# A change to a kernel

A Trainium2 kernel in Tile. Each change is traced through the code before it is run; then its result is given, and at the end why.

## The inputs

From the reference program:

~~~python
D_MODEL = 1024
BATCH = 1
SEQ = 256
DEPTH = 2
N_EVEN = (DEPTH + 1) // 2
N_ODD = DEPTH // 2
D_FF = 2816
NORM_EPS = 1e-6
ATTN_HEADS = 8
HEAD_DIM = 64
ATTN_WIDTH = ATTN_HEADS * HEAD_DIM
ROT_DIM = HEAD_DIM // 4
ROPE_THETA = 500000.0
MOBA_BLOCK = 256
MOBA_TOPK = 3
MOBA_Q_CHUNK = 32
LRU_WIDTH = 512
LRU_HEADS = 8
LRU_HEAD_DIM = LRU_WIDTH // LRU_HEADS
LRU_CONV = 4
LRU_C = 8.0
AB_IN = 3 * ATTN_WIDTH + 2 * LRU_WIDTH
AB_OUT = ATTN_WIDTH + LRU_WIDTH
SC_WIDTH = D_MODEL
SC_CONV = 3
D_MIX = D_MODEL
S5_WIDTH = D_MIX // 2
S5_GROUP_CH = 16
S5_GROUPS = S5_WIDTH // S5_GROUP_CH
S5_STATE = 64
S5_CHUNK = 128
GLA_WIDTH = D_MIX - S5_WIDTH
GLA_HEADS = 4
GLA_DK = GLA_WIDTH // 2
GLA_HEAD_K = GLA_DK // GLA_HEADS
GLA_HEAD_V = GLA_WIDTH // GLA_HEADS
GLA_GATE_RANK = 16
GLA_GATE_TAU = 16.0
GLA_CHUNK = 64
IN_SPLITS = (S5_WIDTH, S5_WIDTH + GLA_DK, S5_WIDTH + 2 * GLA_DK, S5_WIDTH + 2 * GLA_DK + GLA_WIDTH, S5_WIDTH + 2 * GLA_DK + 2 * GLA_WIDTH)
N_EXPERTS = 8
def setup_inputs(seed=0):
    out = dict(first_inputs(seed))
    for name, value in second_inputs(seed + 1).items():
        if name != "x":
            out[name + "_2"] = value
    return out
def setup_inputs(seed=0):
    import zlib
    import numpy as np
    out = dict(_drawn_inputs(seed))
    spreads = {}
    factors = {'lru_gate_a_b': 7.186,
     'lru_gate_x_b': 7.593,
     'mod_b_2': 3.749,
     's5_lam_re_2': 64.0,
     's5_lam_im_2': 29.344,
     's5_log_dt_2': 32.472,
     's5_b_re_2': 33.512,
     's5_b_im_2': 43.824,
     's5_c_re_2': 46.816,
     's5_c_im_2': 40.544,
     's5_b_glu_2': 51.32,
     'gla_b_alpha_2': 8.0,
     'gla_head_gain_2': 5.431,
     'moe_b_router_2': 4.804,
     'ln_ffn_b_2': 3.464}
    for name, (base, spread) in spreads.items():
        noise = np.random.default_rng([zlib.crc32(name.encode()), seed]).standard_normal(out[name].shape)
        drawn = base * np.exp(spread * noise) if base else spread * noise
        out[name] = jnp.asarray(drawn.astype(out[name].dtype))
    for name, factor in factors.items():
        out[name] = (out[name] * factor).astype(out[name].dtype)
    return out
~~~

## The kernel

This version passes the check below. Parts that the changes do not touch are left out, as marked.

~~~python
import math
from contextlib import ExitStack
import concourse.bass as bass
import concourse.tile as tile
from concourse import mybir
from concourse._compat import with_exitstack
from concourse.masks import make_identity
F32 = mybir.dt.float32
F32R = mybir.dt.float32r
I32 = mybir.dt.int32
BF16 = mybir.dt.bfloat16
AF = mybir.ActivationFunctionType
OP = mybir.AluOpType
AX = mybir.AxisListType
D = 1024
S = 256
KT = 8
DFF = 2816
# ... lines 19 to 23 left out
class Kern:
    def __init__(self, ctx, tc, I):
        self.tc, self.nc, self.I, self.ctx = tc, tc.nc, I, ctx
        p = lambda name, **kw: ctx.enter_context(tc.tile_pool(name=name, **kw))
        self.const = p("const", bufs=1)
        self.wp = p("weights", bufs=1)
        self.res = p("resid", bufs=1)
        self.act = p("act", bufs=1)
        self.small = p("small", bufs=4)
        self.prep = p("prep", bufs=1)
        self.dram = p("dram", bufs=1, space=bass.MemoryType.DRAM)
        self.ps = p("psum", bufs=1, space=bass.MemoryType.PSUM)
        nc = self.nc
        self.later = []
        self.ready, self.hold, self.hold_for = {}, (), 0
        self.C = {}
        self.x = [self.res.tile([128, D], F32, name="x%d" % t) for t in range(2)]
        self.C["pre"] = self.const.tile([128, 2, 3, 8], F32, name="pre")
        nc.sync.dma_start(self.x[0], I["x"][0:128, :])
        nc.sync.dma_start(self.C["pre"], I["pre"])
        gate = [I["f1g"][0, c] for c in range(2)]
        self.ahead(gate[:1], 4)
        nc.sync.dma_start(self.x[1], I["x"][128:256, :])
        self.ahead(gate[1:], 2)
        self.ident = self.const.tile([128, 128], F32, name="ident")
        make_identity(nc, self.ident)
# ... lines 50 to 60 left out
    def mm(self):
        return self.ps.tile([128, 512], F32, name="mm", tag="mm", bufs=3)
    def tr(self):
        return self.ps.tile([128, 512], F32, name="tr", tag="tr", bufs=1)
    def f4(self, name, dt=F32, shape=(128, 4, S)):
        return self.act.tile(list(shape), dt, name=name, tag="f4", bufs=12)
    def f2(self, name, shape=(128, 512), dt=F32):
        return self.act.tile(list(shape), dt, name=name, tag="f2", bufs=9)
    def weights(self, src, split=True, cols=2048, parts=1):
# ... lines 70 to 73 left out
        raw = self.wp.tile([128, 2048], F32, name="raw", tag="raw", bufs=4)[:, :cols]
        n = cols // parts
        cuts = [slice(n * i, n * i + n) for i in range(parts)]
# ... lines 77 to 80 left out
        hi = self.wp.tile([128, 2048], F32R, name="whi", tag="whi", bufs=4)[:, :cols]
        lo = self.wp.tile([128, 2048], F32R, name="wlo", tag="wlo", bufs=4)[:, :cols]
        with ExitStack() as st:
            if self.hold_for:
                self.hold_for -= 1
                for ins in self.hold:
                    st.enter_context(tc.issue_after(ins.ins))
            for c in cuts:
                nc.scalar.activation(hi[:, c], raw[:, c], AF.Copy)
                nc.vector.tensor_tensor(lo[:, c], raw[:, c], hi[:, c], op=OP.subtract)
        return hi, lo
    def ahead(self, srcs, parts=1):
        for src in srcs:
            self.ready[(src.tensor.name, src.offset)] = self.weights(src, parts=parts)
    def mm3(self, out, a, b, start, stop, **kw):
        mm = self.nc.tensor.matmul
        mm(out, lhsT=a[0], rhs=b[0], start=start, stop=False, **kw)
        mm(out, lhsT=a[0], rhs=b[1], start=False, stop=False, **kw)
        mm(out, lhsT=a[1], rhs=b[0], start=False, stop=stop, **kw)
    def rsqrt(self, v, n=1, factor=1.0):
        nc = self.nc
        y = self.small.tile([128, 8, n], F32, name="rsq", tag="rsq%d" % n)
        it = self.small.tile([128, n], I32, name="rsi", tag="rsi%d" % n)
        nc.vector.tensor_scalar(it, v.bitcast(I32), 1, None, op0=OP.logical_shift_right)
        nc.vector.tensor_scalar(y[:, 0].bitcast(I32), it, -1, 0x5F3759DF, op0=OP.mult, op1=OP.add)
# ... lines 106 to 116 left out
    def urgent(self):
        return self.tc.high_priority(offset=400)
    def mean_square(self, src):
        junk = self.act.tile([128, 1024], BF16, name="junk", tag="junk", bufs=1)
        ss = self.small.tile([128, 2], F32, name="ss", tag="ss")
        for h in range(2):
            s = slice(512 * h, 512 * h + 512)
            self.nc.scalar.activation(junk[:, s], src[:, s], AF.Square, scale=1.0 / 32, accum_out=ss[:, h:h + 1])
        return ss
    def rms_scale(self, src):
        ss = self.mean_square(src)
# ... lines 128 to 135 stand in the diff
        return [[self.f4(n + str(h), F32R) for n in ("xth", "xtl")] for h in range(2)]
    def transposed(self, src, t, xt, gcols, bcols=None):
        nc = self.nc
        for half in range(2):
            p = self.tr()
            for i in range(4):
                k = 4 * half + i
                nc.tensor.transpose(p[:, 128 * i:128 * i + 128], src[:, 128 * k:128 * k + 128], self.ident)
            xg = self.f2("xg", (128, 4, 128))
            nc.vector.tensor_tensor(xg, p.rearrange("p (k s) -> p k s", k=4),
                                    gcols[:, 4 * half:4 * half + 4].unsqueeze(2).to_broadcast([128, 4, 128]),
                                    op=OP.mult)
            if bcols is not None:
                nc.vector.tensor_tensor(xg, xg, bcols[:, 4 * half:4 * half + 4].unsqueeze(2).to_broadcast([128, 4, 128]),
                                        op=OP.add)
            hi = xt[half][0][:, :, 128 * t:128 * t + 128]
            lo = xt[half][1][:, :, 128 * t:128 * t + 128]
            self.hold = (nc.scalar.activation(hi, xg, AF.Copy),
                         nc.vector.tensor_tensor(lo, xg, hi, op=OP.subtract))
        self.hold_for = 4
    def rows_times(self, xt, width, chunks, out, mid=None, apart=False):
        per = 2048 // width
        ps = [self.mm() for _ in range(2)]
        def one(t, c, w):
            for i in range(per):
                k = c * per + i
                cols = slice(i * width, (i + 1) * width)
                self.mm3(ps[t][:, :width], [x[:, k % 4, 128 * t:128 * t + 128] for x in xt[k // 4]],
                         (w[0][:, cols], w[1][:, cols]), k == 0, k == KT - 1)
        if apart:
            ws = [self.weights(ch) for ch in chunks]
            for t in range(2):
                for c, w in enumerate(ws):
                    one(t, c, w)
        else:
            for c, ch in enumerate(chunks):
# ... lines 172 to 174 left out
                if mid is not None and c == 0:
                    mid()
        with self.urgent():
            for t in range(2):
                out(t, ps[t][:, :width])
    def ffn(self, xt, scales, gate, up, down, dff, ahead=()):
        nc = self.nc
        accs = [self.acc() for _ in range(2)]
        blks = blocks_of(dff)
        span = lambda j: (KT * blks[j][0] // 2048, KT * blks[j][1] // 2048)
        def do_gate(j, mid=None):
            ci, n = span(j)
            sg = {}
            def put(t, p):
                sg[t] = self.f2("sg")[:, :blks[j][1]]
                nc.scalar.activation(sg[t], p, AF.Silu, scale=scales[t] if scales else 1.0)
            self.rows_times(xt, blks[j][1], [gate[ci + i] for i in range(n)], put, mid, apart=j == 0)
# ... lines 192 to 214 left out
        end = len(blks) - 1
# ... lines 216 to 229 left out
        lhs, src = todo[0]
# ... lines 231 to 235 left out
    def down(self, accs, units, first, last):
# ... lines 237 to 241 left out
        for t, h, u, i in order:
            lhs, w = units[u]
            cols = slice(1024 * i + 512 * h, 1024 * i + 512 * h + 512)
# ... lines 245 to 254 left out
    def out_proj(self, lhs, chunks, ahead=()):
        accs = [self.acc() for _ in range(2)]
        self.downs(accs, [(lhs[2 * c:2 * c + 2], ch) for c, ch in enumerate(chunks)], True, ahead)
        return accs
    def post_norm(self, accs, grow, factor, rows=None):
# ... lines 260 to 286 left out
    def cols_of(self, xt, chunks, out):
        ps = [self.mm() for _ in range(2)]
        for c, ch in enumerate(chunks):
            hi, lo = self.weights(ch)
            for b in range(4):
                o = ps[b // 2][:, 256 * (b % 2):256 * (b % 2) + 256]
                for i in range(4):
                    k = 4 * c + i
                    cols = slice(512 * i + 128 * b, 512 * i + 128 * b + 128)
# ... lines 296 to 300 left out
    def split_to(self, dst, src):
        return (self.nc.scalar.activation(dst[0], src, AF.Copy),
                self.nc.vector.tensor_tensor(dst[1], src, dst[0], op=OP.subtract))
# ... lines 304 to 321 left out
    def mixer_attn_lru(self, xt, scales, C, ahead=()):
        nc, I = self.nc, self.I
# ... lines 324 to 332 left out
        cols = C["lru"]
        gates = self.f4("gates", shape=(128, 2, 4, 128))
# ... lines 335 to 353 left out
        for w in range(2):
            for bb in range(2):
                p = self.mm()
                for b2 in range(2):
# ... lines 358 to 360 left out
                    nc.scalar.activation(ri[w][:, b], p[:, 256 * b2:256 * b2 + 256], AF.Tanh,
                                         bias=C["hbias"][:, 4 * w + b:4 * w + b + 1], scale=0.5)
# ... lines 363 to 406 left out
        accs = [self.acc() for _ in range(2)]
        for c in range(2):
            self.down(accs, [([[a[:, 2 * c + i] for a in rec] for i in range(2)], self.weights(I["abo"][2 + c]))], c == 0, False)
        with self.urgent():
            for hq in range(2):
                pt0 = [self.f2("pt0", (128, 2, S)) for _ in range(2)]
                pt1 = [self.f2("pt1", (128, 2, 128)) for _ in range(2)]
                for t in range(2):
                    w = 128 * (t + 1)
                    for s in range(2):
# ... lines 417 to 422 left out
                        sc = self.f2("sc", (128, 2, S))[:, :, :w]
# ... lines 424 to 426 left out
                        mx = self.small.tile([128, 2], F32, name="mx")
                        nc.vector.tensor_reduce(mx, sc, axis=AX.X, op=OP.max, negate=True)
                        sm = self.small.tile([128, 2], F32, name="sm")
# ... lines 430 to 457 left out
        self.hold_for = 2 + len(ahead)
# ... lines 459 to 472 left out
    def mixer_conv(self, xt, scales, C, ahead=()):
        nc, I = self.nc, self.I
# ... lines 475 to 477 left out
        for half in range(2):
# ... lines 479 to 500 left out
    def first_block(self, stages=None):
        nc, I, tc = self.nc, self.I, self.tc
        C = self.C
        C["rope"] = self.const.tile([128, 2, 32], F32, name="rope")
        nc.sync.dma_start(C["rope"], I["rope"])
        C["lru"] = self.const.tile([128, 32], F32, name="lru")
        nc.sync.dma_start(C["lru"], I["lru"])
        C["cconv"] = self.const.tile([128, 24], F32, name="cconv")
        nc.sync.dma_start(C["cconv"], I["cconv"])
        C["hbias"] = self.const.tile([128, 8], F32, name="hbias")
        nc.vector.tensor_scalar(C["hbias"], C["lru"][:, 20:28], 0.5, None, op0=OP.mult)
        C["causal"] = self.const.tile([128, 256], F32, name="causal")
        nc.vector.memset(C["causal"], 0.0)
        nc.gpsimd.affine_select(C["causal"][:, 128:256], C["causal"][:, 128:256], pattern=[[-1, 128]], base=0,
                                channel_multiplier=1, compare_op=OP.is_ge, fill=-1e30)
        for l in range(2):
            for part in range(3):
                if stages is not None and (l, part) not in stages:
                    continue
                grow = self.row(I["post"][l, part])
                after = {(0, 0): I["abi"][6:], (0, 1): I["f2g"][0], (0, 2): I["f1g"][1], (1, 0): I["cwi"][4:],
                         (1, 1): I["f2g"][1], (1, 2): I["win"][0]}[l, part]
                nxt = [after[c] for c in range(after.shape[0])][:2]
                xt = self.xt_tiles()
                with self.urgent():
                    for t in range(2):
                        self.transposed(self.x[t], t, xt, C["pre"][:, l, part])
                    scales = [self.rms_scale(self.x[t]) for t in range(2)]
                if part != 1:
                    n = 1 if part == 0 else 2
                    accs = self.ffn(xt, scales, I["f%dg" % n][l], I["f%du" % n][l], I["f%dd" % n][l], DFF,
                                    nxt)
                    self.post_norm(accs, grow, 0.5)
                elif l == 0:
                    self.post_norm(self.mixer_attn_lru(xt, scales, C, nxt), grow, 1.0)
                else:
                    self.post_norm(self.mixer_conv(xt, scales, C, nxt), grow, 1.0, scales)
    def modulation(self, l):
        nc, I, C = self.nc, self.I, self.C
        cols = self.modc[l]
        for v in range(6):
            acc = self.prep.tile([128, 1024], F32, name="macc", tag="p4", bufs=4)
# ... lines 543 to 552 left out
            if v in (2, 5):
                brow = self.prep.tile([128, 1024], F32, name="brow", tag="p4", bufs=4)[0:1]
                nc.sync.dma_start(brow, I["mod_b"][l, v:v + 1])
                for h in range(2):
                    p = self.mm()[0:1]
                    s_ = slice(512 * h, 512 * h + 512)
                    self.pin(nc.tensor.matmul(p, lhsT=C["ones"][:, 0:1], rhs=acc[:, s_], start=True, stop=True))
                    nc.vector.scalar_tensor_tensor(brow[:, s_], p, 1.0, brow[:, s_], op0=OP.add, op1=OP.add)
                nc.sync.dma_start(self.gates[l][v // 3:v // 3 + 1], brow)
            else:
                p = self.mm()
                for k in range(8):
                    self.pin(nc.tensor.matmul(p[:, k:k + 1], lhsT=acc[:, 128 * k:128 * k + 128], rhs=C["ones"][:, 0:1],
                                              start=True, stop=True))
# ... lines 567 to 573 stand in the diff
            for t in range(2):
                z = self.f4("z", shape=(128, 1024))
                st = self.small.tile([128, 2, 6], F32, name="bst")
                for h in range(2):
                    s = slice(512 * h, 512 * h + 512)
                    nc.vector.tensor_tensor(z[:, s], accs[t][:, s], gate[:, s], op=OP.mult)
# ... lines 580 to 598 stand in the diff
        nc.vector.tensor_scalar(k, k, 12582912.0, None, op0=OP.add)
        nc.vector.tensor_scalar(k, k, 12582912.0, None, op0=OP.subtract)
        nc.vector.scalar_tensor_tensor(dst, k, -6.28125, src, op0=OP.mult, op1=OP.add)
        nc.vector.scalar_tensor_tensor(dst, k, -1.9350051879882812e-3, dst, op0=OP.mult, op1=OP.add)
        nc.vector.scalar_tensor_tensor(dst, k, -3.0199159819567e-7, dst, op0=OP.mult, op1=OP.add)
        nc.vector.tensor_scalar(dst, dst, 3.1415925, -3.1415925, op0=OP.min, op1=OP.max)
    def sin_cos(self, sn, cs, ang):
        nc = self.nc
        nc.scalar.activation(sn, ang, AF.Sin)
        nc.scalar.activation(cs, ang, AF.Abs)
        nc.scalar.activation(cs, cs, AF.Sin, bias=self.halfpi, scale=-1.0)
    def s5_prepare(self, l):
        nc, I, C = self.nc, self.I, self.C
        sd = self.sd[l]
        pp = self.prep
        p4 = lambda name, shape=(128, 1024): pp.tile(list(shape), F32, name=name, tag="p4", bufs=4)
        pc = pp.tile([128, 3, 16], F32, name="s5p", bufs=1)
        nc.sync.dma_start(pc, I["s5p"][l])
        lre, lim = pc[:, 0], pc[:, 1]
        w = pp.tile([128, 19, 16], F32, name="s5w", bufs=1)
        tt = lambda o, a, b, op: nc.vector.tensor_tensor(o, a, b, op=op)
# ... lines 620 to 626 left out
        nc.scalar.activation(w[:, 6], w[:, 2], AF.Sin, scale=0.5)
        nc.scalar.activation(w[:, 7], w[:, 0], AF.Tanh, scale=0.5)
        ts(w[:, 8], w[:, 7], -1.0, OP.mult, 1.0, OP.add)
        nc.vector.reciprocal(w[:, 8], w[:, 8])
        nc.vector.scalar_tensor_tensor(w[:, 8], w[:, 7], 2.0, w[:, 8], op0=OP.mult, op1=OP.mult)
        ts(w[:, 9], w[:, 8], 1.0, OP.add)
        gp = pp.tile([128, 2, 16, 5], F32, name="s5g", bufs=1)
        fp = pp.tile([128, 2, 16, 4], F32, name="s5f", bufs=1)
# ... lines 635 to 646 left out
        nc.vector.reciprocal(w[:, 12], w[:, 12])
# ... lines 648 to 653 left out
        tt(w[:, 13], w[:, 13], w[:, 14], OP.subtract)
# ... lines 655 to 683 left out
        nc.scalar.activation(ang, ang, AF.Sin, bias=self.halfpi, scale=-1.0)
        nc.sync.dma_start(sd[11], ang)
        yield
        for blk in range(4):
# ... lines 688 to 707 left out
            T = p4("s5T", (128, 2, 4, 4, 32))
# ... lines 709 to 738 left out
            for s in range(4):
                rows = slice(32 * s, 32 * s + 32)
# ... lines 741 to 748 left out
    def s5_states(self, l, u2):
        nc = self.nc
        accs = [self.acc() for _ in range(2)]
# ... lines 752 to 801 left out
    def s5_gate(self, l, yg):
        nc, C = self.nc, self.C
# ... lines 804 to 808 left out
        for b in range(4):
            o = ps[b // 2][:, 256 * (b % 2):256 * (b % 2) + 256]
            for k in range(4):
                cols = slice(512 * k + 128 * b, 512 * k + 128 * b + 128)
# ... lines 813 to 822 left out
        nc, C = self.nc, self.C
        tt = lambda o, a, b, op: nc.vector.tensor_tensor(o, a, b, op=op)
# ... lines 825 to 827 left out
        nc.scalar.activation(T, T, AF.Tanh, scale=0.5)
# ... lines 829 to 848 left out
    def gla(self, l, qk, b64, b128, va, sg, mid):
        nc, C = self.nc, self.C
        tt = lambda o, a, b, op: nc.vector.tensor_tensor(o, a, b, op=op)
        q, k = qk[:, 0:2].rearrange("p a b -> p (a b)"), qk[:, 2:4].rearrange("p a b -> p (a b)")
        sm = self.f4("S", shape=(128, 2, 4, 128))
        Sm = [sm[:, s] for s in range(2)]
        X = self.f2("Sx", (128, 4, 128))
        for s in range(2):
            nc.gpsimd.memset(Sm[s], 0.0)
        def put(level, lhs, rhs):
            n = 1 << level
            for s in range(2):
                p = self.mm()
                rows = slice(64 * s, 64 * s + 64)
# ... lines 863 to 936 left out
    def mixer_s5_gla(self, l, xt, ahead=()):
        nc, I, C = self.nc, self.I, self.C
# ... lines 939 to 951 left out
        for k in range(KT):
            cols = slice(128 * k, 128 * k + 128)
            self.mm3(p[:, 0:256], (hi[:, cols], lo[:, cols]), [x[:, k % 4, :] for x in xt[k // 4]], k == 0, k == KT - 1)
        al = self.f2("al", (128, 256))
        nc.scalar.activation(al[0:16], p[0:16, 0:256], AF.Copy)
        zz = self.f2("zz", (128, 2, S))
        p = self.mm()
# ... lines 959 to 961 left out
        for b in range(2):
            nc.scalar.activation(zz[:, b], p[:, 256 * b:256 * b + 256], AF.Identity, bias=C["balpha"][:, l, b:b + 1])
        b64, b128 = self.gla_decays(zz)
        st = self.s5_states(l, u2)
        qk = self.f4("qk2")
        def put_qk(b, p):
            nc.scalar.activation(qk[:, b], p, AF.Copy, scale=0.125 if b < 2 else 1.0)
        self.cols_of(xt, [I["win"][l, 2], I["win"][l, 3]], put_qk)
        va = self.f4("va", shape=(128, 2, 512))
        def put_v(t, p):
            nc.scalar.activation(va[:, t], p, AF.Copy)
        self.rows_times(xt, 512, [I["win"][l, 4], I["win"][l, 5]], put_v)
        sg = self.f4("sg", shape=(128, 2, 512))
        hg = self.f2("hg")
        nc.sync.dma_start(hg, bass.AP(tensor=I["hgain"].tensor, offset=I["hgain"][l].offset, ap=[[0, 128], [1, 512]]))
        def put_g(t, p):
            th = self.f2("gth")
            nc.scalar.activation(th, p, AF.Tanh, scale=0.5)
            nc.vector.scalar_tensor_tensor(sg[:, t], th, 1.0, p, op0=OP.add, op1=OP.mult)
            nc.vector.scalar_tensor_tensor(sg[:, t], sg[:, t], 0.5, hg, op0=OP.mult, op1=OP.mult)
        self.rows_times(xt, 512, [I["win"][l, 6], I["win"][l, 7]], put_g)
# ... lines 983 to 988 left out
    def second_setup(self, layers=(0, 1)):
        nc, I, C = self.nc, self.I, self.C
        for name, shape in (("modb", [128, 2, 6, 8]), ("lncol", [128, 4, 2, 8]), ("bglu", [128, 2, 4]),
                            ("balpha", [128, 2, 2]), ("s5d", [128, 2, 16]), ("cvec", [128, 8])):
            C[name] = self.const.tile(shape, F32, name=name)
            nc.sync.dma_start(C[name], I[name])
        C["masks"] = self.const.tile([128, 8, 128], mybir.dt.uint8, name="masks")
        mf = self.f4("mf", shape=(128, 8, 128))
        nc.sync.dma_start(mf, I["masks"])
        nc.vector.tensor_copy(C["masks"], mf)
        C["cact"] = self.const.tile([128, 8], F32, name="cact")
        nc.scalar.activation(C["cact"], C["cvec"], AF.Silu)
        C["hglu"] = self.const.tile([128, 2, 4], F32, name="hglu")
        nc.vector.tensor_scalar(C["hglu"], C["bglu"], 0.5, None, op0=OP.mult)
        C["ones"] = self.const.tile([128, 128], F32, name="ones")
        nc.gpsimd.memset(C["ones"], 1.0)
        C["reset"] = self.const.tile([128, 256], F32, name="reset")
        nc.gpsimd.memset(C["reset"], 1.0)
        nc.gpsimd.memset(C["reset"].rearrange("p (a b) -> p a b", b=64)[:, :, 0:1], 0.0)
        C["count"] = self.const.tile([128, 64], F32, name="count")
        nc.gpsimd.iota(C["count"], pattern=[[1, 64]], base=1, channel_multiplier=0, allow_small_or_imprecise_dtypes=True)
        self.halfpi = self.const.tile([128, 1], F32, name="halfpi")
        nc.vector.memset(self.halfpi, math.pi / 2)
        self.modc = [self.res.tile([128, 6, 8], F32, name="modc%d" % l) for l in range(2)]
        self.sd = [self.dram.tile([13, 128, 1024], F32, name="s5d%d" % l) for l in range(2)]
        self.gates = [self.dram.tile([2, 1024], F32, name="gates%d" % l) for l in range(2)]
        self.prepared = {}
# ... lines 1016 to 1057 stand in the diff
        def begin(e):
            oh, oht = [], []
            for t in range(2):
                pe = posm[t][:, e:e + 1]
                if base:
                    pb = self.small.tile([128, 1], F32, name="pb")
                    nc.vector.tensor_scalar(pb, pe, float(-base), None, op0=OP.add)
                    pe = pb
                o = self.act.tile([128, 128], F32, name="oh", tag="oh", bufs=8)
                nc.vector.tensor_scalar(o, C["slots"], pe, None, op0=OP.is_equal)
                oh.append(o)
                p = self.tr()
                nc.tensor.transpose(p[:, 0:128], pe.to_broadcast([128, 128]), self.ident)
                o = self.act.tile([128, 128], F32R, name="oht", tag="oh", bufs=8)
                nc.vector.tensor_scalar(o, p[:, 0:128], C["slot"], None, op0=OP.is_equal)
                oht.append(o)
            xg = [self.f4(n, F32R, (128, 8, 128)) for n in ("xgh", "xgl")]
            for half in range(2):
                p = self.tr()
                for i in range(4):
                    k = 4 * half + i
                    o = p[:, 128 * i:128 * i + 128]
                    for t in range(2):
                        nc.tensor.matmul(o, lhsT=ns[t][:, 128 * k:128 * k + 128], rhs=oh[t], start=t == 0, stop=t == 1)
                full = self.f2("xgf", (128, 4, 128))
                for i in range(4):
# ... lines 1084 to 1090 stand in the diff
            for c in range(2):
                hi, lo = self.weights(I[w][e, 2 * j + c])
                for i in range(4):
                    k = 4 * c + i
                    cols = slice(512 * i, 512 * i + 512)
                    self.mm3(p, [x[:, k] for x in state[e][1]], (hi[:, cols], lo[:, cols]), k == 0, k == 7)
            return p
        def do_gate(e, j):
            sg = self.f2("esg")
            nc.scalar.activation(sg, product(e, j, "mg"), AF.Silu)
            return sg
        def do_up(e, j, sg):
            h = self.f2("eh")
            nc.vector.tensor_tensor(h, product(e, j, "mu"), sg, op=OP.mult)
            return h
        def turn(h):
            p = self.tr()
            for i in range(4):
                nc.tensor.transpose(p[:, 128 * i:128 * i + 128], h[:, 128 * i:128 * i + 128], self.ident)
            ht = [self.f2(n, (128, 4, 128), F32R) for n in ("eth", "etl")]
            self.split_to(ht, p.rearrange("p (a b) -> p a b", a=4))
            return ht
        def do_down(e, j, ht):
# ... lines 1114 to 1116 left out
            for c in range(2):
                hi, lo = self.weights(I["md"][e, 2 * j + c])
                for i in range(2):
                    k = 2 * c + i
                    for half in range(2):
                        cols = slice(1024 * i + 512 * half, 1024 * i + 512 * half + 512)
                        self.mm3(acc[:, 512 * half:512 * half + 512], [x[:, k] for x in ht],
                                 (hi[:, cols], lo[:, cols]), j == 0 and k == 0, j == nb - 1 and k == 3)
        def end(e):
            oht, _, acc = state.pop(e)
            ys = [self.f4(n, F32R, (128, 1024)) for n in ("ysh", "ysl")]
            self.split_to(ys, acc)
            for t in range(2):
                for half in range(2):
                    s = slice(512 * half, 512 * half + 512)
                    p = self.mm()
                    for w in range(2):
                        nc.tensor.matmul(p, lhsT=oht[t], rhs=ys[w][:, s], start=w == 0, stop=w == 1)
                    if e == 0 and base == 0:
                        nc.vector.tensor_scalar(fsum[t][:, s], p, comb[t][:, e:e + 1], None, op0=OP.mult)
                    else:
# ... lines 1138 to 1237 stand in the diff
    c = np.ascontiguousarray
    def kblocks(w):
        k, n = w.shape
        out = []
        for f0, fw in blocks_of(n):
            b = w[:, f0:f0 + fw].reshape(k // 128, 128, fw)
            per = 2048 // fw
            out.append(b.reshape(k // 128 // per, per, 128, fw).transpose(0, 2, 1, 3).reshape(-1, 128, 2048))
        return c(np.concatenate(out, 0))
    def rblocks(w):
        return c(w.reshape(-1, 2, 128, 1024).transpose(0, 2, 1, 3).reshape(-1, 128, 2048))
    A["x"] = c(inputs["x"].reshape(S, D))
# ... lines 1250 to 1259 left out
    col = lambda v: v.reshape(-1, 128).T
    cw = inputs["lru_conv_w"][0]
    A["lru"] = c(np.concatenate([
        cw.reshape(4, 4, 128).transpose(2, 1, 0).reshape(128, 16), col(inputs["lru_conv_b"][0]),
        col(inputs["lru_gate_a_b"][0].reshape(-1)), col(inputs["lru_gate_x_b"][0].reshape(-1)),
        col(inputs["lru_lambda"][0])], 1))
    A["cconv"] = c(inputs["c_conv_w"][0].reshape(3, 8, 128).transpose(2, 1, 0).reshape(128, 24))
    g = np.zeros((128, 2, 4, 128), np.float32)
    for w, name in enumerate(("lru_gate_a_w", "lru_gate_x_w")):
# ... lines 1269 to 1271 left out
    A["gates"] = g
    pos = np.arange(S, dtype=np.float32)
# ... lines 1274 to 1281 left out
    for n in ("ln_mix_g", "ln_mix_b", "ln_ffn_g", "ln_ffn_b"):
        A[n] = c(inputs[n + "_2"])
    A["lncol"] = c(np.stack([inputs[n + "_2"].reshape(2, 8, 128).transpose(2, 0, 1)
                             for n in ("ln_mix_g", "ln_mix_b", "ln_ffn_g", "ln_ffn_b")], 1))
# ... lines 1286 to 1301 left out
    for w, pre in enumerate(("s5_b", "s5_c")):
        for ri, post in enumerate(("_re_2", "_im_2")):
# ... lines 1304 to 1307 left out
            for g2 in range(2):
                bc[:, :, g2, :, w, ri, :, g2, :] = v[:, :, :, g2].transpose(0, 1, 3, 2, 4)
# ... lines 1310 to 1317 left out
    A["g2"] = kblocks(inputs["ffn_w_gate_2"][0])
    A["u2"] = kblocks(inputs["ffn_w_up_2"][0])
    A["d2"] = rblocks(inputs["ffn_w_down_2"][0])
    for n, name in (("mg", "moe_w_gate_2"), ("mu", "moe_w_up_2")):
        A[n] = np.stack([kblocks(w) for w in inputs[name][0]])
    A["md"] = np.stack([rblocks(w) for w in inputs["moe_w_down_2"][0]])
    A["wr"] = c(inputs["moe_w_router_2"][0].reshape(8, 128, 8).transpose(1, 0, 2))
    A["br"] = c(inputs["moe_b_router_2"][0])
    return A
@with_exitstack
def body(ctx, tc, I, out):
# ... lines 1329 to 1336 stand in the diff
    from concourse.bass_utils import run_bass_kernel_spmd as _run
    arrays = prep(inputs)
    nc = _bacc.Bacc("TRN2", target_bir_lowering=False, num_devices=1)
    I = {n: nc.dram_tensor("in_" + n, a.shape, mybir.dt.from_np(a.dtype), kind="ExternalInput").ap()
         for n, a in arrays.items()}
    out = nc.dram_tensor("out_0_dram", (S, D), F32, kind="ExternalOutput").ap()
    with tile.TileContext(nc) as tc:
        body(tc, I, out)
    r = _run(nc, [{"in_" + n: a for n, a in arrays.items()}], core_ids=[0])
    return r.results[0]["out_0_dram"].reshape(1, S, D)
~~~

## The check

Each version is built for the chip and then run in the instruction-level simulator with its race detector on. The run must end, and the outputs must be finite and agree with the reference within bounds. A version can fail by a data race, a semaphore race, a deadlock, NaN or inf, wrong values, a read of memory that it has not written, or a refusal by the build. The simulator fills memory that was never written with NaN and refuses most reads of bytes that still belong to an earlier tile. Tile gives a tile its slot at its first write; tiles of one tag take their slots in the order in which the code first writes them, while other ready work may be reordered; a deadlock over slots is found when the kernel is built. The race detector takes semaphore waits and drains, with what follows from them, as order. Queue order serves between TensorE's matmuls and transposes, except in the row-tile case below; on another engine it does not order a compute instruction's write after an earlier compute instruction's read, whatever the distance. It also counts as data races, when nothing orders them, two engines on one PSUM bank and 32-partition quadrant, reads included; two matmuls from different row tiles of one tiling mode into one bank and quadrant; and two Pool instructions in which different Q7 cores both read or both write the same 16 partitions, the cores being counted from each operand's start partition. A wait on an engine's compute instruction covers its earlier compute instructions. Most reads of SBUF or PSUM bytes last written under another tensor's name are refused, padding included.

## Change 1, to the kernel above

~~~diff
--- before.py
+++ after.py
@@ -128,8 +128,11 @@
         v = self.small.tile([128, 1], F32, name="ssv", tag="ssv")
         self.nc.vector.tensor_scalar(v, ss[:, 0:1], ss[:, 1:2], RMS_EPS, op0=OP.add, op1=OP.add)
         return self.rsqrt(v)
-    def row(self, src):
-        g = self.f4("grow", shape=(128, 1024))
+    def row(self, src, spare=False):
+        if spare:
+            g = self.prep.tile([128, 1024], F32, name="srow", tag="p4", bufs=4)
+        else:
+            g = self.f4("grow", shape=(128, 1024))
         self.nc.sync.dma_start(g, bass.AP(tensor=src.tensor, offset=src.offset, ap=[[0, 128], [1, 1024]]))
         return g
     def xt_tiles(self):
@@ -567,7 +570,7 @@
                 nc.vector.scalar_tensor_tensor(cols[:, v], p[:, 0:8], 1.0 if v in (1, 4) else 0.0, C["modb"][:, l, v],
                                                op0=OP.add, op1=OP.add)
             yield
-    def layer_norm(self, accs, gate, grow, brow):
+    def layer_norm(self, accs, gate, router=None):
         nc = self.nc
         ns = []
         with self.urgent():
@@ -580,19 +583,33 @@
                     nc.vector.scalar_tensor_tensor(z[:, s], self.x[t][:, s], math.sqrt(2.0), z[:, s],
                                                    op0=OP.mult, op1=OP.add)
                     nc.vector.bn_stats(st[:, h], z[:, s])
+                if router is not None:
+                    lp = router.products(z)
                 mv = self.small.tile([128, 2], F32, name="bmv")
                 nc.vector.bn_aggr(mv, st)
                 v = self.small.tile([128, 1], F32, name="ssv", tag="ssv")
                 nc.vector.tensor_scalar(v, mv[:, 1:2], LN_EPS, None, op0=OP.add)
                 r = self.rsqrt(v)
+                if router is not None:
+                    router.select(t, lp, mv[:, 0:1], r)
                 for h in range(2):
                     s = slice(512 * h, 512 * h + 512)
                     nc.vector.tensor_scalar(z[:, s], z[:, s], mv[:, 0:1], r, op0=OP.subtract, op1=OP.mult)
                 ns.append(z)
+        return ns
+    def set_x(self, ns, grow, brow):
+        for h in range(2):
+            s = slice(512 * h, 512 * h + 512)
+            for t in range(2):
+                self.nc.vector.tensor_tensor(self.x[t][:, s], ns[t][:, s], grow[:, s], op=OP.mult)
+                self.nc.vector.tensor_tensor(self.x[t][:, s], self.x[t][:, s], brow[:, s], op=OP.add)
+    def store(self, ns, grow, brow, out):
         for t in range(2):
-            nc.gpsimd.tensor_tensor(self.x[t], ns[t], grow, op=OP.mult)
-            nc.gpsimd.tensor_tensor(self.x[t], self.x[t], brow, op=OP.add)
-        return ns
+            for h in range(2):
+                s = slice(512 * h, 512 * h + 512)
+                self.nc.vector.tensor_tensor(ns[t][:, s], ns[t][:, s], grow[:, s], op=OP.mult)
+                self.nc.vector.tensor_tensor(ns[t][:, s], ns[t][:, s], brow[:, s], op=OP.add)
+                self.nc.sync.dma_start(out[128 * t:128 * t + 128, s], ns[t][:, s])
     def reduce_angle(self, dst, src, k):
         nc = self.nc
         nc.vector.tensor_scalar(k, src, 1.0 / (2 * math.pi), None, op0=OP.mult)
@@ -1016,42 +1033,51 @@
         for l in layers:
             self.prepared[l] = [self.modulation(l), self.s5_prepare(l)]
             self.later += self.prepared[l]
-    def second_block(self, layers=(0, 1), stop=None):
+    def second_block(self, out, layers=(0, 1), stop=None):
         nc, I, C = self.nc, self.I, self.C
-        src = self.x
-        lncol = None
         while self.later:
             self.pump(1)
+        src, cols = self.x, {}
         for l in layers:
-            mc = self.modc[l]
             for part in range(2):
-                sc, shf = mc[:, 3 * part + 1], mc[:, 3 * part]
-                if lncol is not None:
-                    ab = self.small.tile([128, 2, 8], F32, name="ab")
-                    nc.vector.tensor_tensor(ab[:, 0], sc, lncol[0], op=OP.mult)
-                    nc.vector.tensor_tensor(ab[:, 1], sc, lncol[1], op=OP.mult)
+                sc, shf = self.modc[l][:, 3 * part + 1], self.modc[l][:, 3 * part]
+                if cols:
+                    i = 2 - 2 * part
+                    g, b = (C["lncol"][:, i + k, l if part else l - 1] for k in range(2))
+                    ab = self.res.tile([128, 2, 8], F32, name="ab%d%d" % (l, part))
+                    nc.vector.tensor_tensor(ab[:, 0], sc, g, op=OP.mult)
+                    nc.vector.tensor_tensor(ab[:, 1], sc, b, op=OP.mult)
                     nc.vector.tensor_tensor(ab[:, 1], ab[:, 1], shf, op=OP.add)
                     sc, shf = ab[:, 0], ab[:, 1]
+                cols[l, part] = sc, shf
+        router = Router(self, *cols[1, 1]) if 1 in layers else None
+        for l in layers:
+            for part in range(2):
                 name = "mix" if part == 0 else "ffn"
-                i = 2 * part
                 if part == 0 or l == 0:
                     xt = self.xt_tiles()
                     with self.urgent():
                         for t in range(2):
-                            self.transposed(src[t], t, xt, sc, shf)
+                            self.transposed(src[t], t, xt, *cols[l, part])
+                    if src is not self.x:
+                        self.set_x(src, *rows)
                     if part == 0:
-                        accs = self.mixer_s5_gla(l, xt, [I["g2"][c] for c in range(2)] if l == 0 else ())
+                        nxt = I["g2"] if l == 0 else I["mg"][0]
+                        accs = self.mixer_s5_gla(l, xt, [nxt[c] for c in range(2)])
                     else:
                         accs = self.ffn(xt, None, I["g2"], I["u2"], I["d2"], DFF2,
                                         [I["win"][1, c] for c in range(2)])
+                    gate = self.row(self.gates[l][part])
+                    rows = [self.row(I["ln_%s_%s" % (name, c)][l], (l, part) == (1, 0)) for c in "gb"]
                 else:
-                    accs = self.moe(src, sc, shf)
-                rows = [self.row(a) for a in (self.gates[l][part], I["ln_%s_g" % name][l], I["ln_%s_b" % name][l])]
-                src = self.layer_norm(accs, *rows)
-                lncol = C["lncol"][:, i, l], C["lncol"][:, i + 1, l]
+                    load = lambda: [self.row(a, True) for a in (self.gates[1][1], I["ln_ffn_g"][1], I["ln_ffn_b"][1])]
+                    accs, (gate, *rows) = self.moe(router, src, *cols[1, 1], lambda: self.set_x(src, *rows), load)
+                src = self.layer_norm(accs, gate, router if (l, part) == (1, 0) else None)
                 if stop == (l, part):
+                    self.set_x(src, *rows)
                     return
-    def experts(self, base, ns, sc, shf, posm, comb, fsum):
+        self.store(src, *rows, out)
+    def experts(self, base, ns, sc, shf, posm, comb, fsum, between=None, load=None):
         nc, I, C = self.nc, self.I, self.C
         nb = DFF2 // 512
         state = {}
@@ -1084,7 +1110,7 @@
                     k = 4 * half + i
                     nc.scalar.activation(full[:, i], p[:, 128 * i:128 * i + 128], AF.Identity,
                                          bias=shf[:, k:k + 1], scale=sc[:, k:k + 1])
-                self.split_to([a[:, 4 * half:4 * half + 4] for a in xg], full)
+                self.hold = self.split_to([a[:, 4 * half:4 * half + 4] for a in xg], full)
             state[e] = oht, xg
         def product(e, j, w):
             p = self.mm()
@@ -1138,100 +1164,136 @@
                         nc.vector.scalar_tensor_tensor(fsum[t][:, s], p, comb[t][:, e:e + 1], fsum[t][:, s],
                                                        op0=OP.mult, op1=OP.add)
         todo = [(e, j) for e in range(8) for j in range(nb)]
-        begin(0)
+        with self.urgent():
+            begin(0)
+        self.hold_for = 2 if self.hold else 0
         h = do_up(0, 0, do_gate(0, 0))
+        rows = ended = None
         for n, (e, j) in enumerate(todo):
             if j == 2 and e < 7:
                 begin(e + 1)
+            if (e, j) == (0, 3) and between is not None:
+                between()
+            if (e, j) == (7, 4) and load is not None:
+                rows = load()
             if n + 1 < len(todo):
                 sg = do_gate(*todo[n + 1])
                 ht = turn(h)
+                if ended is not None:
+                    end(ended)
+                    ended = None
                 h = do_up(*todo[n + 1], sg)
             else:
                 ht = turn(h)
             do_down(e, j, ht)
             if j == nb - 1:
-                end(e)
-    def moe(self, src, sc, shf):
+                ended = e
+        end(ended)
+        return rows
+    def moe(self, router, src, sc, shf, between, load):
         nc, I, tc, C = self.nc, self.I, self.tc, self.C
+        with self.urgent():
+            cnti = router.ranks()
+        fsum = [self.f4("fsum", shape=(128, 1024)) for _ in range(2)]
+        rows = self.experts(0, src, sc, shf, router.posm, router.comb, fsum, between, load)
+        most = nc.values_load(cnti[0:1, 0:1], min_val=0, max_val=S)
+        with tc.If(most > 128):
+            self.experts(128, src, sc, shf, router.posm, router.comb, fsum)
+        return fsum, rows
+class Router:
+    def __init__(self, k, sc, shf):
+        nc, I, C = k.nc, k.I, k.C
+        self.k = k
         tt = lambda o, a, b, op: nc.vector.tensor_tensor(o, a, b, op=op)
-        wr = self.const.tile([128, 8, 8], F32, name="wr")
+        wr = k.const.tile([128, 8, 8], F32, name="wr")
         nc.sync.dma_start(wr, I["wr"])
-        br = self.const.tile([128, 8], F32, name="br")
+        br = k.const.tile([128, 8], F32, name="br")
         nc.sync.dma_start(br, bass.AP(tensor=I["br"].tensor, offset=I["br"].offset, ap=[[0, 128], [1, 8]]))
-        upper = self.const.tile([128, 128], F32, name="upper")
-        nc.gpsimd.memset(upper, 1.0)
-        nc.gpsimd.affine_select(upper, upper, pattern=[[1, 128]], base=-1, channel_multiplier=-1,
+        self.upper = k.const.tile([128, 128], F32, name="upper")
+        nc.gpsimd.memset(self.upper, 1.0)
+        nc.gpsimd.affine_select(self.upper, self.upper, pattern=[[1, 128]], base=-1, channel_multiplier=-1,
                                 compare_op=OP.is_ge, fill=0.0)
-        before = self.const.tile([128, 8, 8], F32, name="before")
-        nc.gpsimd.memset(before, 1.0)
-        nc.gpsimd.affine_select(before, before, pattern=[[1, 8], [-1, 8]], base=-1, channel_multiplier=0,
+        self.before = k.const.tile([128, 8, 8], F32, name="before")
+        nc.gpsimd.memset(self.before, 1.0)
+        nc.gpsimd.affine_select(self.before, self.before, pattern=[[1, 8], [-1, 8]], base=-1, channel_multiplier=0,
                                 compare_op=OP.is_ge, fill=0.0)
-        C["slots"] = self.const.tile([128, 128], F32, name="slots")
+        C["slots"] = k.const.tile([128, 128], F32, name="slots")
         nc.gpsimd.iota(C["slots"], pattern=[[1, 128]], base=0, channel_multiplier=0, allow_small_or_imprecise_dtypes=True)
-        C["slot"] = self.const.tile([128, 1], F32, name="slot")
+        C["slot"] = k.const.tile([128, 1], F32, name="slot")
         nc.gpsimd.iota(C["slot"], pattern=[[0, 1]], base=0, channel_multiplier=1, allow_small_or_imprecise_dtypes=True)
-        keep = lambda name, n=8: [self.const.tile([128, n], F32, name=name + str(t)) for t in range(2)]
-        sel, comb, posm = keep("sel"), keep("comb"), keep("posm")
+        keep = lambda name, n=8: [k.const.tile([128, n], F32, name=name + str(t)) for t in range(2)]
+        self.sel, self.comb, self.posm = keep("sel"), keep("comb"), keep("posm")
+        self.w = k.const.tile([128, 8, 8], F32, name="wrs")
+        sw = k.const.tile([128, 8, 8], F32, name="wrh")
+        tt(self.w, wr, sc.unsqueeze(2).to_broadcast([128, 8, 8]), OP.mult)
+        tt(sw, wr, shf.unsqueeze(2).to_broadcast([128, 8, 8]), OP.mult)
+        self.sums = k.const.tile([128, 2, 8], F32, name="wsum")
+        for i, w in enumerate((self.w, sw)):
+            p = k.mm()
+            for c in range(8):
+                nc.tensor.matmul(p[:, 0:8], lhsT=C["ones"], rhs=w[:, c], start=c == 0, stop=c == 7)
+            if i == 0:
+                nc.vector.tensor_copy(self.sums[:, 0], p[:, 0:8])
+            else:
+                tt(self.sums[:, 1], p[:, 0:8], br, OP.add)
+    def products(self, z):
+        k, nc = self.k, self.k.nc
+        lp = k.mm()
+        for half in range(2):
+            p = k.tr()
+            for i in range(4):
+                c = 4 * half + i
+                nc.tensor.transpose(p[:, 128 * i:128 * i + 128], z[:, 128 * c:128 * c + 128], k.ident)
+            zt = k.f2("zt", (128, 4, 128))
+            nc.scalar.activation(zt, p.rearrange("p (a b) -> p a b", a=4), AF.Copy)
+            for i in range(4):
+                c = 4 * half + i
+                nc.tensor.matmul(lp[:, 0:8], lhsT=zt[:, i], rhs=self.w[:, c], start=c == 0, stop=c == 7)
+        return lp
+    def select(self, t, lp, mean, r):
+        k, nc = self.k, self.k.nc
+        tt = lambda o, a, b, op: nc.vector.tensor_tensor(o, a, b, op=op)
+        col = lambda name, n=1: k.small.tile([128, n], F32, name=name)
+        lg = col("lg", 8)
+        nc.vector.scalar_tensor_tensor(lg, self.sums[:, 0], mean, lp[:, 0:8], op0=OP.mult, op1=OP.subtract)
+        nc.vector.scalar_tensor_tensor(lg, lg, r, self.sums[:, 1], op0=OP.mult, op1=OP.subtract)
+        a = lg.unsqueeze(2).to_broadcast([128, 8, 8])
+        b = lg.unsqueeze(1).to_broadcast([128, 8, 8])
+        cmp = k.small.tile([128, 2, 8, 8], F32, name="cmp", bufs=1)
+        tt(cmp[:, 0], b, a, OP.is_lt)
+        tt(cmp[:, 1], b, a, OP.is_equal)
+        tt(cmp[:, 1], cmp[:, 1], self.before, OP.mult)
+        tt(cmp[:, 0], cmp[:, 0], cmp[:, 1], OP.add)
+        rk = col("rk", 8)
+        nc.vector.tensor_reduce(rk, cmp[:, 0], axis=AX.X, op=OP.add)
+        nc.vector.tensor_scalar(self.sel[t], rk, 2.0, None, op0=OP.is_lt)
+        mx = col("lmx")
+        nc.vector.tensor_reduce(mx, lg, axis=AX.X, op=OP.min)
+        ex = col("lex", 8)
+        nc.scalar.activation(ex, lg, AF.Exp, bias=mx, scale=-1.0)
+        tt(ex, ex, self.sel[t], OP.mult)
+        sm = col("lsm")
+        nc.vector.tensor_reduce(sm, ex, axis=AX.X, op=OP.add)
+        nc.vector.reciprocal(sm, sm)
+        nc.vector.tensor_scalar(self.comb[t], ex, sm, None, op0=OP.mult)
+    def ranks(self):
+        k, nc, C = self.k, self.k.nc, self.k.C
+        sel, posm = self.sel, self.posm
         for t in range(2):
-            lp = self.mm()
-            for half in range(2):
-                p = self.tr()
-                for i in range(4):
-                    k = 4 * half + i
-                    nc.tensor.transpose(p[:, 128 * i:128 * i + 128], src[t][:, 128 * k:128 * k + 128], self.ident)
-                xf = self.f2("xf", (128, 4, 128))
-                for i in range(4):
-                    k = 4 * half + i
-                    nc.scalar.activation(xf[:, i], p[:, 128 * i:128 * i + 128], AF.Identity,
-                                         bias=shf[:, k:k + 1], scale=sc[:, k:k + 1])
-                for i in range(4):
-                    k = 4 * half + i
-                    nc.tensor.matmul(lp[:, 0:8], lhsT=xf[:, i], rhs=wr[:, k], start=k == 0, stop=k == 7)
-            lg = self.small.tile([128, 8], F32, name="lg")
-            tt(lg, lp[:, 0:8], br, OP.add)
-            a = lg.unsqueeze(2).to_broadcast([128, 8, 8])
-            b = lg.unsqueeze(1).to_broadcast([128, 8, 8])
-            cmp = self.small.tile([128, 2, 8, 8], F32, name="cmp", bufs=1)
-            tt(cmp[:, 0], b, a, OP.is_gt)
-            tt(cmp[:, 1], b, a, OP.is_equal)
-            tt(cmp[:, 1], cmp[:, 1], before, OP.mult)
-            tt(cmp[:, 0], cmp[:, 0], cmp[:, 1], OP.add)
-            rk = self.small.tile([128, 8], F32, name="rk")
-            nc.vector.tensor_reduce(rk, cmp[:, 0], axis=AX.X, op=OP.add)
-            nc.vector.tensor_scalar(sel[t], rk, 2.0, None, op0=OP.is_lt)
-            mx = self.small.tile([128, 1], F32, name="lmx")
-            nc.vector.tensor_reduce(mx, lg, axis=AX.X, op=OP.max, negate=True)
-            ex = self.small.tile([128, 8], F32, name="lex")
-            nc.scalar.activation(ex, lg, AF.Exp, bias=mx)
-            tt(ex, ex, sel[t], OP.mult)
-            sm = self.small.tile([128, 1], F32, name="lsm")
-            nc.vector.tensor_reduce(sm, ex, axis=AX.X, op=OP.add)
-            nc.vector.reciprocal(sm, sm)
-            nc.vector.tensor_scalar(comb[t], ex, sm, None, op0=OP.mult)
-        for t in range(2):
-            p = self.mm()
+            p = k.mm()
             if t:
                 nc.tensor.matmul(p[:, 0:8], lhsT=C["ones"], rhs=sel[0], start=True, stop=False)
-            nc.tensor.matmul(p[:, 0:8], lhsT=upper, rhs=sel[t], start=t == 0, stop=True)
+            nc.tensor.matmul(p[:, 0:8], lhsT=self.upper, rhs=sel[t], start=t == 0, stop=True)
             nc.vector.scalar_tensor_tensor(posm[t], p[:, 0:8], 1.0, sel[t], op0=OP.add, op1=OP.mult)
             nc.vector.tensor_scalar(posm[t], posm[t], -1.0, None, op0=OP.add)
-        p = self.mm()
+        p = k.mm()
         for t in range(2):
             nc.tensor.matmul(p[:, 0:8], lhsT=C["ones"], rhs=sel[t], start=t == 0, stop=t == 1)
-        cnt = self.const.tile([128, 1], F32, name="cnt")
+        cnt = k.const.tile([128, 1], F32, name="cnt")
         nc.vector.tensor_reduce(cnt, p[:, 0:8], axis=AX.X, op=OP.max)
-        cnti = self.const.tile([128, 1], I32, name="cnti")
+        cnti = k.const.tile([128, 1], I32, name="cnti")
         nc.vector.tensor_copy(cnti, cnt)
-        fsum = [self.f4("fsum", shape=(128, 1024)) for _ in range(2)]
-        self.experts(0, src, sc, shf, posm, comb, fsum)
-        most = nc.values_load(cnti[0:1, 0:1], min_val=0, max_val=S)
-        with tc.If(most > 128):
-            self.experts(128, src, sc, shf, posm, comb, fsum)
-        return fsum
-    def store(self, out):
-        for t in range(2):
-            self.nc.sync.dma_start(out[128 * t:128 * t + 128, :], self.x[t])
+        return cnti
 def prep(inputs):
     import numpy as np
     A = {}
@@ -1329,8 +1391,7 @@
     k = Kern(ctx, tc, I)
     k.second_setup()
     k.first_block()
-    k.second_block()
-    k.store(out)
+    k.second_block(out)
 def kernel(**inputs):
     import numpy as np
     import concourse.bacc as _bacc
~~~

### Trace

1. Hunks in order.
- `row`: `spare` puts the row in `prep`, tag `p4`, 4 slots, instead of tag `f4`, 12 slots.
- `layer_norm`: loses `grow`, `brow`; calls `router.products(z)` and `router.select`. `set_x` (VectorE, writes `self.x`) and `store` (VectorE in place on `ns`, four DMAs to `out`) replace the GpSimd tail.
- `second_block`: four `cols` pairs built first, `ab` in `res`; `Router` built early; `set_x` deferred; `mg[0]` prefetched in mixer (1,0); rows of (1,0) and (1,1) on `p4`.
- `begin`: sets `self.hold`.
- `experts`: `hold_for`, `between()` at (0,3), `load()` at (7,4), `end` delayed by one trip.
- `moe`/`Router`: scale and shift folded into `wrs`, `wsum`; negated logits; tags `mm`, `tr`, `f2`, pool `small`.
- `body`: old `store` removed.

2. `cols` indices. `if cols:` skips only (0,0). For (0,1), `i = 0`, layer 0: mix gain and bias of layer 0. For (1,0), `i = 2`, layer `l - 1 = 0`: ffn of layer 0. For (1,1), `i = 0`, layer 1. `prep` stacks mix_g, mix_b, ffn_g, ffn_b on that axis, so each pair belongs to the preceding norm. `modc` is written by the generators that `while self.later` drains before these reads; `pump` is left out. The names `ab01`, `ab10`, `ab11` are distinct, 64 bytes each.

3. Is `self.x` current when `layer_norm` reads it? (0,0): `src is self.x`, no `set_x`. (0,1) and (1,0): `self.set_x(src, *rows)` precedes the reassignment of `rows`, so it uses the previous norm's pair. (1,1): `accs, (gate, *rows) = self.moe(...)` binds only after `moe` returns, so the lambda sees the (1,0) rows and `src`. `between` is passed to the base-0 call only, so it runs once. `set_x` reads `ns` and overwrites `x`; `moe` takes `src`, never `x`. The last `rows` are ffn g, b of layer 1, and `store` covers rows 0:256, columns 0:1024.

4. Router algebra. With n = (z − mean)·r, the logit is r·(z·w − mean·Σw) + Σ(shf·wr) + br, w = wr·sc. `sums[:, 0]` is Σw on every partition (`lhsT=C["ones"]`, 8 accumulating matmuls), `sums[:, 1]` the rest. First instruction: `sums0·mean − lp`. Second: that times `r`, minus `sums1`, which is −logit. `is_lt` on negated values equals the old `is_gt`; the tie term is symmetric. `min(lg)` = −max(logit), and `Exp(-1·lg + mx)` = exp(logit − max). `products` reads `z` before the in-place normalisation, a read-then-write on one tile that Tile tracks. Only rounding differs, in fp32; a flip of the second expert needs a near tie.

5. Operands. Each new VectorE instruction takes at most one PSUM tensor (`lp[:, 0:8]`, `p[:, 0:8]`); the Trainium skill, "PSUM — Partial Sum Buffer", allows one and excludes pointer scalars from the count. `mean` and `r` are SBUF scalars from partition 0; `r` already serves as one. `zt` is a 4-byte-element ScalarE copy out of PSUM into SBUF. All SBUF inputs start at partition 0. The Pool instructions are moved unchanged, full 128 partitions. `wr`, `br`, `upper`, `before`, `slots`, `slot` are each written in `__init__` ahead of any read.

6. PSUM groups in `products`. `lp` is an `mm` tile, `p` the `tr` tile, so the transposes between c = 3 and c = 4 land in another bank and leave the written-bits of `lp` alone. `tr` has one slot: half 1 waits for the `zt` copy of half 0, which needs only an `f2` slot. `lp` for t = 0 and t = 1 take two of three `mm` slots; `accs` come from `acc()`, which is left out.

7. Tag `p4`, 4 slots. g, b of (1,0) take two and are released by `between()` at (0,3). `load()` at (7,4) takes three later. It fires only if `nb > 4`; `DFF2` is left out, and `between` at j = 3 has the same dependence. These three stay live across `tc.If`, and no code inside the `If` uses `p4`. Peak three of four.

8. Tag `f4`, 12 slots, at (0,1) and (1,0). The old tail held `ns` 2, g, b until GpSimd finished, with no dependence on `xt`. Now `xt` 4, `ns` 2, rows 2 make 8. `set_x` depends on `ns` and rows only, so it releases them without needing a slot. In `layer_norm` (1,0): gate 1 plus `z` 2.

9. Tag `f4` inside `experts`. Live throughout: `ns` 2 (needed again in the `If`), `fsum` 2 from `end(0)`. `xg(e)` lives from (e−1, 2) to the `do_up` of (e, nb−1), coded in trip (e, nb−2). In trip (e+1, 0), `end(e)` takes `ys` 2 while `xg(e+1)` is live: 2+2+2+2 = 8. At j = 2: `ns`, `fsum`, two `xg` pairs, 8. The final rows no longer sit on `f4`. Under 12 everywhere, the `If` included.

10. Delayed `end`. Trip (e+1, 0) runs `do_gate(e+1, 1)`, `turn(h)`, `end(e)`, `do_up`, `do_down(e+1, 0)`. So `split_to(ys, acc)` reads `acc(e)` before the first write of `acc(e+1)` in code order, and one acc slot would suffice. `state.pop(e)` follows `do_down(e, nb−1)`; `do_down` extends `state[e]` in lines left out. Last trip: no `end` inside, `ended = 7`, `end(ended)` after the loop; `end(6)` ran at (7,0). Tag `oh`, 8 slots: `oht(e)` 2 freed at (e+1,0), `begin(e+2)` at (e+1,2) adds 4 to `oht(e+1)` 2, six live. `mm` in `end` is freed by its VectorE reader. `f2`: `sg`, `h`, `ht` 2, far below 9.

11. Prefetch and holds. `mg[0][0]`, `mg[0][1]` hold 2 of 4 `whi` and `wlo` slots until `product(0, 0, "mg")`; `layer_norm` and the router call no `weights`. The match in `ready` is by name and offset, and `I["mg"][0][c]` equals `I[w][0, c]`; the lookup is left out. `hold_for = 2` puts two later splits behind the last `split_to` of `begin(0)`, which needs `ranks`, `oh`, `tr`, `f2`, `f4`, none dependent on those two splits: no cycle. In the `If`, `begin(0)` resets `self.hold` before `hold_for = 2`, so edges stay within the block. After the block `self.hold` is stale, but no `weights` call follows.

12. Removed waits and space. GpSimd writes to `x` become VectorE writes under Tile's tracking. The four output DMAs touch disjoint bytes. Growth is `wrs` 256, `wrh` 256, `wsum` 64, `ab` 192 bytes, with the `small` `ab` tag gone and `xf` replaced on an existing tag; the total cannot be formed.

13. No printed line yields a fault. The riskiest new access is `split_to(ys, acc)` in the delayed `end`, closed by its position ahead of `do_down(e, j, ht)`. Residual risks are a slot cycle in unseen lines, an `nb` too small for `load`, and a routing flip by rounding. The version is expected to pass.

Verdict before the run: it passes the check (chance of passing: 72 in 100).

### Result

The version passed the check.

## Why change 1 passed

A near version deadlocked:

~~~text
DeadlockException: Deadlock detected!
Tile xgh_19968 (needed by I-19951, BassTileConditionalBlock from kernel.py::1197) is waiting for a slot of tag 'f4' of pool 'act' (bufs=12); only 7 of that tag's slots are held (by fsum_12509, fsum_12510, grow_19620, grow_19622, grow_19624, z_12357, z_12425), but this control-flow block can't start until as many are free as its body uses.
If the tiles on a line above must be live at the same time, raise bufs= for their tag or give some of them another tag.
  line 1401, in kernel: with tile.TileContext(nc) as tc:
~~~

From that version to this one:

~~~diff
--- before.py
+++ after.py
@@ -129,6 +129,9 @@
         self.nc.vector.tensor_scalar(v, ss[:, 0:1], ss[:, 1:2], RMS_EPS, op0=OP.add, op1=OP.add)
         return self.rsqrt(v)
-    def row(self, src):
-        g = self.f4("grow", shape=(128, 1024))
+    def row(self, src, spare=False):
+        if spare:
+            g = self.prep.tile([128, 1024], F32, name="srow", tag="p4", bufs=4)
+        else:
+            g = self.f4("grow", shape=(128, 1024))
         self.nc.sync.dma_start(g, bass.AP(tensor=src.tensor, offset=src.offset, ap=[[0, 128], [1, 1024]]))
         return g
@@ -1066,7 +1069,7 @@
                                         [I["win"][1, c] for c in range(2)])
                     gate = self.row(self.gates[l][part])
-                    rows = [self.row(I["ln_%s_%s" % (name, c)][l]) for c in "gb"]
+                    rows = [self.row(I["ln_%s_%s" % (name, c)][l], (l, part) == (1, 0)) for c in "gb"]
                 else:
-                    load = lambda: [self.row(a) for a in (self.gates[1][1], I["ln_ffn_g"][1], I["ln_ffn_b"][1])]
+                    load = lambda: [self.row(a, True) for a in (self.gates[1][1], I["ln_ffn_g"][1], I["ln_ffn_b"][1])]
                     accs, (gate, *rows) = self.moe(router, src, *cols[1, 1], lambda: self.set_x(src, *rows), load)
                 src = self.layer_norm(accs, gate, router if (l, part) == (1, 0) else None)
~~~

The tightest place is tag `f4` (`bufs=12`) at `with tc.If(most > 128):`. The deciding rule comes from the message, not from a skill page: a control-flow block "can't start until as many are free as its body uses".

In the near version `load()` at `(e, j) == (7, 4)` took its rows through `self.f4("grow", ...)`. They are read only after the block, by `layer_norm` and `store`, so they stayed live across it. The message lists 7 holders: two `fsum`, two `z` (the `ns` tiles) and three `grow`, likely these rows. That left 12 − 7 = 5 free, and `xgh_19968` waited.

The protecting line is `self.row(a, True)` in `load` (hunk 2), which reaches the `spare` branch of `row` (hunk 1) and tag `p4`. Only `fsum` and `z` stay on `f4`: 4 held, 8 free. The body's demand is not printed; the two results bound it at 6 to 8. On `p4` the three rows fit 4 slots, and no printed line of the block allocates there.

The kernel before the change also held 4, because it called `self.row` after `moe` returned. The (1,0) rows are released at `between()` and are likely absent from the message; moving only the `load` rows was not run.

On a chip. No chip run of this version is shown, and a pass in the simulator leaves that open.

The trace in hindsight. Step 9 named the protecting fact, "The final rows no longer sit on `f4`", under the wrong rule. Its total of 8, applied with "the `If` included", is false for the block: 5 free slots were refused, so the body needs at least 6, and 4 + 6 makes at least 10. By its count of 4 the near version totals 7 + 4 = 11 and would have built. Step 13 put the main risk at `split_to(ys, acc)`; the shown fault was at the `If`. Steps 2, 6, 7, 10 and 11 rested on left-out lines. The pass settles `nb > 4`, the slot-cycle doubt, and routing rounding for these inputs in the simulator.

To carry over. When a change moves an allocation ahead of a `tc.If` and its reader stays after it, count that tag's tiles held across the block. Compare the free slots with what the whole body claims at entry, which here exceeded the code-order peak.
